# A change to a kernel

A Trainium2 kernel in raw Bass. Each change is traced through the code before it is run; then its result is given, and at the end why.

## The inputs

From the reference program:

~~~python
D_MODEL = 1024
BATCH = 1
SEQ = 512
DEPTH = 1
N_META = 16
BLOCK_Q = 128
A_HEADS = 8
A_HEAD_DIM = 64
A_WIDTH = A_HEADS * A_HEAD_DIM
IDX_HEADS = 8
IDX_DIM = 64
TOPK_MAX = 256
B_HEADS = 8
B_NOPE = 64
B_ROPE = 32
B_V = 64
B_WIDTH = B_HEADS * B_V
Q_LORA = 256
KV_LORA = 128
ROPE_THETA = 10000.0
REL_BUCKETS = 32
REL_MAX_DIST = 128
D_MIX = A_WIDTH + B_WIDTH
IN_SPLITS = (
    A_WIDTH,
    A_WIDTH,
    A_WIDTH,
    A_WIDTH,
    IDX_HEADS * IDX_DIM,
    IDX_DIM,
    IDX_HEADS,
    Q_LORA,
    KV_LORA,
    B_ROPE,
    B_WIDTH,
)
D_IN = sum(IN_SPLITS)
IN_OFFSETS = tuple(int(v) for v in np.cumsum(IN_SPLITS)[:-1])
ALPHA = (2.0 * DEPTH) ** 0.25
BETA = (8.0 * DEPTH) ** -0.25
LN_EPS = 1e-5
RMS_EPS = 1e-6
NEG = float(np.finfo(np.float32).min)
kernel_name = "hymba_dsa_mla_deepnorm"
_drawn_inputs = setup_inputs
def setup_inputs(seed: int = 0) -> dict:
    key = jax.random.key(seed)
    ks = jax.random.split(key, 16)
    f32 = jnp.float32
    nrm = lambda k, shape: jax.random.normal(k, shape, dtype=f32)
    return {
        "x": nrm(ks[0], (BATCH, SEQ, D_MODEL)),
        "meta_tokens": nrm(ks[1], (N_META, D_MODEL)),
        "ln_emb_g": 1.0 + 0.02 * nrm(ks[2], (D_MODEL,)),
        "ln_emb_b": 0.02 * nrm(ks[3], (D_MODEL,)),
        "w_in": nrm(ks[4], (DEPTH, D_MODEL, D_IN)) * D_MODEL ** -0.5,
        "w_uq": nrm(ks[5], (DEPTH, Q_LORA, B_HEADS * (B_NOPE + B_ROPE))) * Q_LORA ** -0.5,
        "q_norm_g": 1.0 + 0.02 * nrm(ks[6], (DEPTH, Q_LORA)),
        "w_ukv": nrm(ks[7], (DEPTH, KV_LORA, B_HEADS * (B_NOPE + B_V))) * KV_LORA ** -0.5,
        "kv_norm_g": 1.0 + 0.02 * nrm(ks[8], (DEPTH, KV_LORA)),
        "rel_bias": 0.2 * nrm(ks[9], (REL_BUCKETS, A_HEADS)),
        "w_out": nrm(ks[10], (DEPTH, D_MIX, D_MODEL)) * (D_MIX ** -0.5) * BETA,
        "ln_post_g": 1.0 + 0.02 * nrm(ks[11], (DEPTH, D_MODEL)),
        "ln_post_b": 0.02 * nrm(ks[12], (DEPTH, D_MODEL)),
    }
def setup_inputs(seed=0):
    import zlib
    import numpy as np
    out = dict(_drawn_inputs(seed))
    spreads = {}
    factors = {'ln_emb_g': 2.732,
     'ln_emb_b': 2.824,
     'q_norm_g': 8.0,
     'kv_norm_g': 8.0,
     'rel_bias': 8.0,
     'ln_post_g': 2.829,
     'ln_post_b': 2.887}
    for name, (base, spread) in spreads.items():
        noise = np.random.default_rng([zlib.crc32(name.encode()), seed]).standard_normal(out[name].shape)
        drawn = base * np.exp(spread * noise) if base else spread * noise
        out[name] = __import__('jax').numpy.asarray(drawn.astype(out[name].dtype))
    for name, factor in factors.items():
        out[name] = (out[name] * factor).astype(out[name].dtype)
    return out
~~~

## The kernel

This version passes the check below. Parts that the changes do not touch are left out, as marked.

~~~python
import math
from contextlib import ExitStack
import concourse.bass as bass
import concourse.mybir as mybir
import numpy as np
F32 = mybir.dt.float32
F32R = mybir.dt.float32r
BF16 = mybir.dt.bfloat16
ALU = mybir.AluOpType
ACT = mybir.ActivationFunctionType
AX_X = mybir.AxisListType.X
P = 128
D = 1024
DC = D // P
META = 16
NQ = 512
T = META + NQ
QT = NQ // P
TILES = [(4, META), (0, P), (1, P), (2, P), (3, P)]
HEADS = 8
HD = 64
PAIRS = HEADS // 2
ROPE = 32
QL = 256
KVL = 128
TOPK = 128
PICKED = TOPK - META
ROUNDS = PICKED // 8
SWAP = [*range(16, 32), *range(16)]
BUCKETS = 32
ALPHA = 2.0 ** 0.25
LN_EPS = 1e-5
RMS_EPS = 1e-6
SCALE_A = HD ** -0.5
SCALE_B = (HD + ROPE) ** -0.5
SCALE_W = HEADS ** -0.5
MASKED = float(2.0 ** 100)
FUTURE = -1e38
TAKEN = -3.4e38
QA, KA, VA, GA, QI, KI, WI, CQ, CKV, KPE, GB = 0, 512, 1024, 1536, 2048, 2560, 2624, 2632, 2888, 3016, 3048
CHUNKS = [(128 * j, min(128, T - 128 * j)) for j in range(5)]
KEYS = [r if j < QT else 2 * r for j, (t0, r) in enumerate(CHUNKS)]
NK = [META + 128 * (i + 1) for i in range(QT)]
POFF = [0, 144, 416, 816]
PW = 1344
SOFF = [800, 0, 1024, 272]
UNITS = [[3, 1, 0], [2]]
CO = [0, 512, 912, 1184, 1328]
IOFF = [896, 1024, 512, 0]
IW = 1280
VECW = 656
RING = 4
RAW = 3
BLOCKS = [("cq", 0), ("cq", 1), ("ckv", 0), ("kk", 0), ("qi", 0), ("qi", 1), ("gate", 0), ("gate", 1), ("qi", 2),
# ... lines 55 to 59 left out
EXTRA = [("out", 4), ("out", 5)]
NB = {b: n for n, b in enumerate(BLOCKS)}
UPQ = [(("uv", 0), 4), (("uqk", 2), 0), (("uqk", 2), 2), (("uqk", 2), 4)]
UPK = [(("uv", 0), 6), (("uv", 0), 7), (("uqk", 2), 6), (("uqk", 2), 7)]
SLOT, PREV = [], []
# ... lines 65 to 70 left out
    SLOT.append(_pos % RING)
    PREV.append(_owner.get(_pos % RING))
    _owner[_pos % RING] = len(SLOT) - 1
    _pos += 1
LOW_BY_DVE = [b in (("out", 0), ("out", 2), ("out", 4)) for b in BLOCKS]
FIRST_BLOCKS = 2
DIRECT = (0,)
HIGH_AT = [sum(2 if n in DIRECT else 1 for n in range(u + 1)) for u in range(DC)]
def last_reader(b):
    kind, n = BLOCKS[b]
    return {"ckv": ("ckv", 0, 1), "kk": ("kk", 0, 1),
            "uqpe": ("qpe", 1, 0), "uv": ("kn", 1, 1), "uqk": ("kn", 3, 1), "va": ("va", n // 2, 4),
            "ka": ("ka", n, 1), "out": ("out", n, 3)}.get(kind, (kind, n, 0))
def schedule():
    order, loaded = [], [0]
    def need(block, extra=0):
        while loaded[0] < len(BLOCKS) and (loaded[0] <= NB[block] or extra):
            prev = PREV[loaded[0]]
            if (prev is not None and ("J",) + last_reader(prev) not in order
                    or BLOCKS[loaded[0]] in EXTRA and ("S", 2 * HEADS - 1) not in order):
                assert loaded[0] > NB[block], (block, BLOCKS[prev])
                break
            extra -= loaded[0] > NB[block]
            order.append(("W", loaded[0]))
            loaded[0] += 1
    def job(kind, n=0, m=0, extra=1):
        block = {"cq": ("cq", 1), "ckv": ("ckv", 0), "kk": ("kk", 0), "qpe": ("uqpe", 0), "uv": ("uv", 0),
                 "qn": UPQ[n % PAIRS][0], "kn": UPK[n % PAIRS][0], "va": ("va", 2 * n + 1)}.get(kind, (kind, n))
        need(block)
        order.append(("J", kind, n, m))
        need(block, extra)
# ... lines 102 to 121 left out
    def pick(count):
        for _ in range(min(count, len(halves))):
            order.append(("TOPK", *halves.pop(0)))
# ... lines 125 to 218 left out
    for half in range(2):
# ... lines 220 to 236 left out
ORDER = schedule()
JOBS = [s[1:] for s in ORDER if s[0] == "J"]
NJ = {j: n for n, j in enumerate(JOBS)}
LAST_PIECES = [(0, 448), (448, 832), (832, D)]
TAIL = min(n for n, j in enumerate(JOBS) if j[0] == "out" and j[1] >= 4)
FRONT = range(NJ["uv", 0, 0], NJ["va", 0, 0] + 1)
def bank_of(j):
    if j in FRONT:
        n = (0, 2, 3, 1)[(j - FRONT[0]) % 4]
        return n if n >= 2 else (FRONT[0] + n) % 2
    if j >= TAIL:
        n = (j - TAIL) % 4
        return n if n >= 2 else (TAIL + n) % 2
    return j % 2
BANK = [bank_of(j) for j in range(len(JOBS))]
PRIOR = [max([i for i in range(j) if BANK[i] == BANK[j]], default=None) for j in range(len(JOBS))]
EMPTY = {"cq": (1, 0), "ckv": (1, 0), "kk": (4, 2), "qi": (1, 1), "gate": (1, 0), "qpe": (0, 2), "uv": (1, 0),
         "qn": (1, 1), "kn": (1, 1), "va": (1, 0), "qa": (2, 2), "ka": (4, 4), "out": (0, 1), "tq": (2, 0)}
BY_ACT, BY_DVE = [0], [0]
# ... lines 256 to 258 left out
BLOCK_OF = {"cq": lambda n, m: [("cq", 0), ("cq", 1)], "ckv": lambda n, m: [("ckv", 0)],
# ... lines 260 to 262 left out
MIXED = [s[1] for s in ORDER if s[0] == "MIX"]
LAST_JOB = [NJ[last_reader(_b)] for _b in range(len(BLOCKS))]
LAST_IN_JOB = max(n for n, j in enumerate(JOBS) if j[0] not in ("out", "tq"))
DROP_ROUNDS = (P - PICKED) // 8
TOPK_HALF = [lambda r: (3,), lambda r: (0, 1, 2) if r < DROP_ROUNDS else (1, 2)]
def topk_count(r, half):
    return 2 * sum(len(TOPK_HALF[half](n)) for n in range(r))
def build(nc, x, meta, ln_emb_g, ln_emb_b, rel_bias, ln_post_g, ln_post_b, weights, gains, onehot, cos_t,
          sin_t, out):
    vec_dram = nc.dram_tensor("bias_vector", (HEADS, VECW), F32, kind="Internal").ap()
    bias_dram = nc.dram_tensor("bias_by_distance", (HEADS, P, VECW), F32, kind="Internal").ap()
    ctx = ExitStack()
    with ctx:
        def sb(name, shape, dt=F32, into=None):
            return (into or ctx).enter_context(nc.sbuf_tensor(name, shape, dt))
        def sem(name):
            return ctx.enter_context(nc.semaphore(name))
        res = sb("res", [P, QT, D])
        hh = sb("hh", [P, DC, T], F32R)
        hl = sb("hl", [P, DC, T], F32R)
        raw = sb("raw", [P, RAW, DC, P])
        wh = sb("wh", [P, DC, RING * P], F32R)
# ... lines 285 to 305 left out
        mv = sb("mv", [P, 5, 2])
        rstd = sb("rstd", [P, 5])
# ... lines 308 to 313 left out
        gcol, bcol = gain[:, 0:DC], gain[:, DC:2 * DC]
# ... lines 315 to 334 left out
        bias = sb("bias", [P, 4, T], into=sparse)
# ... lines 336 to 352 left out
        ps_s = ctx.enter_context(nc.psum_tensor("ps_s", [P, 1536], F32))
        ps_t = ctx.enter_context(nc.psum_tensor("ps_t", [P, 1024], F32))
        ps_o = ctx.enter_context(nc.psum_tensor("ps_o", [P, 512], F32))
        ps_j = ctx.enter_context(nc.psum_tensor("ps_j", [P, 2, 512], F32))
        x_in = [sem(f"x_in{t}") for t in range(5)]
        par_in = sem("par_in")
# ... lines 359 to 361 left out
        raw_in = [sem(f"raw_in{s}") for s in range(RAW)]
# ... lines 363 to 368 left out
        made = sem("made")
        w_low = sem("w_low")
        w_low_dve = sem("w_low_dve")
        w_high = sem("w_high")
        w_high_dve = sem("w_high_dve")
        w_high_pool = sem("w_high_pool")
        xn_dve = sem("xn_dve")
        xn_act = sem("xn_act")
        first_in = [sem(f"first_in{b}") for b in range(FIRST_BLOCKS)]
        scaled = sem("scaled")
        res_done = sem("res_done")
        zeroed = sem("zeroed")
        stats = sem("stats")
        root = sem("root")
        xn_done = sem("xn_done")
        x_t = sem("x_t")
        h_aff = sem("h_aff")
        h_aff_act = sem("h_aff_act")
        h_high = sem("h_high")
# ... lines 388 to 392 left out
        meta_s = sem("meta_s")
# ... lines 394 to 398 left out
        vec_cp = sem("vec_cp")
# ... lines 400 to 437 left out
        def hbank(c):
            return (ps_s[:, 512:1024], ps_o[:, :], ps_t[:, 512:1024], ps_s[:, 1024:1536])[c % 4]
        def unit(u):
            i, a = u % 4, u // 4
            return (2 * i, 2 * i + 1), slice(META + 256 * a, META + 256 * a + 256)
        def ibank(h, u):
            w = (512, 512, 256)[u]
            if h % 2 == 0:
                return ps_s[:, 512 * u:512 * u + w]
            return ps_o[:, 0:w] if u == 2 else ps_t[:, 512 * u:512 * u + w]
        def job_bank(j):
            if BANK[j] >= 2:
                return ps_t[:, 512 * BANK[j] - 1024:512 * BANK[j] - 512]
            return ps_j[:, BANK[j], :]
        def vec_bank(n):
            return (ps_s[0:HEADS, 0:512], ps_t[0:HEADS, P:P + VECW - 512])[n]
        def mixed(low_, c):
            if c < 4:
                return (hl if low_ else hh)[:, c, 0:NQ]
            return (mbl if low_ else mbh)[:, c - 4, :]
        def cells(buf, b):
            kind = BLOCKS[b][0]
            rows = 4 if kind == "uqpe" else DC
            cols = {"kk": HD + ROPE + HEADS}.get(kind, P)
            return buf[:, 0:rows, 0:cols]
        def raw_of(b):
            return cells(raw[:, b % RAW, :, :], b)
        def ring_of(high, b):
            buf, slot = (wh if high else wl), SLOT[b]
            if slot >= RING:
                buf, slot = (wxh if high else wxl), slot - RING
            return cells(buf[:, :, slot * P:slot * P + P], b)
        def low_made(eng, b):
            eng.wait_ge(w_low, max(LOW_BY_DVE[:b + 1].count(False), FIRST_BLOCKS) + 4 - FIRST_BLOCKS)
            if any(LOW_BY_DVE[:b + 1]):
                eng.wait_ge(w_low_dve, LOW_BY_DVE[:b + 1].count(True))
        def slot_free(eng, b):
            if PREV[b] is not None:
                eng.wait_ge(job_mm, LAST_JOB[PREV[b]] + 1)
            if SLOT[b] >= RING:
                eng.wait_ge(s_min, 8 * HEADS)
        def high_made(eng, b):
            eng.wait_ge(w_high, b + 1 - FIRST_BLOCKS)
        def low_part(eng, b, done):
            high_made(eng, b)
            slot_free(eng, b)
            eng.tensor_tensor(ring_of(False, b), raw_of(b), ring_of(True, b).bitcast(F32),
                              ALU.subtract).then_inc(done, 1)
        def high_part(act, b):
            act.wait_ge(raw_in[b % RAW], 16 * (b // RAW + 1))
            slot_free(act, b)
            act.activation(ring_of(True, b), raw_of(b), ACT.Copy).then_inc(w_high, 1)
        def q_free(act, kind, n):
            if kind == "qi" and n >= 2:
                act.wait_ge(i_mm, 3 * (n - 1))
            if kind == "qa":
                act.wait_ge(i_mm, 3 * PAIRS)
                if n >= 2:
                    act.wait_ge(s_mm, 2 * (HEADS + 2 * n - 2))
        def k_free(act, n):
            if n:
                act.wait_ge(s_mm, 2 * (HEADS + 2 * n))
            else:
                act.wait_ge(s_mm, 2 * HEADS)
                act.wait_ge(job_mm, NJ["kn", PAIRS - 1, 1] + 1)
                act.wait_ge(rope_t, 2)
                act.wait_ge(low_dve, 3)
                act.wait_ge(kp, 5)
                act.wait_ge(qpe_in, 32 * PAIRS)
        block = ctx.enter_context(nc.Block())
        @block.sync
        def _(sp):
            sp.dma_start(x_meta, meta).then_inc(x_in[4], 16)
            def tile_in(t):
                sp.dma_start(res[:, t, :], x[0, t * P:(t + 1) * P, :]).then_inc(x_in[t], 16)
            tile_in(0)
            tile_in(1)
            sp.dma_start(gain[:, :], gains).then_inc(par_in, 16)
            sp.dma_start(rb[:, :], rel_bias).then_inc(par_in, 16)
            sp.dma_start(oh_sb, onehot).then_inc(oh_in, 16)
            tile_in(2)
            for half in range(2):
                c = slice(4 * half, 4 * half + 4)
                for b in range(FIRST_BLOCKS):
                    sp.dma_start(raw[:, b, c, :], weights[b, :, c, :]).then_inc(raw_in[b] if half else first_in[b], 16)
            tile_in(3)
            for b in range(FIRST_BLOCKS, len(BLOCKS)):
                if b >= RAW:
                    low_made(sp, b - RAW)
                sp.dma_start(raw_of(b), cells(weights[b], b)).then_inc(raw_in[b % RAW], 16)
                if b == 5:
                    sp.dma_start(cos_sb[:, :], cos_t).then_inc(tab_in, 16)
                    sp.dma_start(sin_sb[:, :], sin_t).then_inc(tab_in, 16)
                if b == 3:
                    sp.wait_ge(x_t, 1)
                    sp.dma_start(emb_g, ln_emb_g.partition_broadcast(P)).then_inc(emb_in, 16)
                    sp.dma_start(emb_b, ln_emb_b.partition_broadcast(P)).then_inc(emb_in, 16)
# ... lines 535 to 537 left out
            for t in range(QT - 1):
                sp.wait_ge(y_pool, t + 1)
                sp.dma_start(out[0, t * P:(t + 1) * P, :], res[:, t, :]).then_inc(y_out, 16)
            for n in (0, 2):
                a, b = LAST_PIECES[n]
                sp.wait_ge(y_done, n + 1)
                sp.dma_start(out[0, NQ - P:NQ, a:b], res[:, QT - 1, a:b]).then_inc(y_out, 16)
            sp.wait_ge(y_out, 16 * (QT + 2))
        @block.gpsimd
        def _(pool):
# ... lines 548 to 560 left out
            pool.affine_select(out=ci[:, NQ - P:NQ], in_=ci[:, NQ - P:NQ], compare_op=ALU.is_ge, fill=FUTURE,
                               base=0, pattern=[[-1, P]], channel_multiplier=1).then_inc(made, 1)
            for i in range(QT):
                last = mask[:, POFF[i] + NK[i] - 144:POFF[i] + NK[i]]
                pool.affine_select(out=last, in_=last, compare_op=ALU.is_ge, fill=MASKED, base=META,
                                   pattern=[[-1, 144]], channel_multiplier=1).then_inc(made, 1)
            def first_high(n):
                pool.wait_ge(raw_in[0] if n else first_in[0], 16)
                c = slice(4 * n, 4 * n + 4)
                pool.tensor_copy(wh[:, c, 0:P], raw[:, 0, c, :]).then_inc(w_high_pool, 1)
            first_high(0)
            first_high(1)
            for n in range(4):
                c = slice(2 * n, 2 * n + 2)
                pool.wait_ge(w_high_pool, n // 2 + 1)
                pool.wait_ge(w_high_dve, n // 2 + 1)
                pool.tensor_tensor(wl[:, c, 0:2 * P].rearrange("p c (b n) -> p b c n", b=2), raw[:, 0:2, c, :],
                                   wh[:, c, 0:2 * P].rearrange("p c (b n) -> p b c n", b=2).bitcast(F32),
                                   ALU.subtract).then_inc(w_low, 1)
            for stage, *arg in ORDER:
                if stage == "W":
                    if arg[0] > 1 and not LOW_BY_DVE[arg[0]]:
                        low_part(pool, arg[0], w_low)
                elif stage == "RES":
                    t = arg[0] // 2
                    pool.wait_ge(emb_in, 32)
                    pool.wait_ge(x_t, DC + 1)
                    if arg[0] % 2 == 0:
                        pool.tensor_tensor(res[:, t, :], res[:, t, :], emb_g, ALU.mult).then_inc(res_done, 1)
                    else:
                        pool.wait_ge(res_done, 2 * t + 1)
                        pool.tensor_tensor(res[:, t, :], res[:, t, :], emb_b, ALU.add).then_inc(res_done, 1)
                elif stage == "KPE":
                    k0, k1 = k_b[HD:HD + ROPE, 0, :], k_b[HD:HD + ROPE, 1, :]
# ... lines 595 to 597 left out
                    pool.wait_ge(tab_in, 32)
                    pool.tensor_tensor(k1, k1, cos_sb[HD:HD + ROPE, :], ALU.mult).then_inc(kp, 1)
                    pool.tensor_tensor(k0, k0, sin_sb[HD:HD + ROPE, :], ALU.mult).then_inc(kp, 1)
                    pool.wait_ge(kp, 3)
                    pool.tensor_tensor(k0, k0, k1, ALU.add).then_inc(kp, 1)
                    pool.wait_ge(kp, 4)
                    pool.tensor_copy(k1, k0).then_inc(kp, 1)
# ... lines 605 to 637 left out
                elif stage == "LNC" and arg[0] == QT - 2:
# ... lines 639 to 641 left out
                    pool.wait_ge(xn_done, t + 1)
                    pool.tensor_tensor(y, y, post_b, ALU.add).then_inc(y_pool, 1)
                elif stage == "LNC" and arg[0] < QT - 1:
                    t = arg[0]
                    y = res[:, t, :]
                    pool.wait_ge(post_in, 32)
                    pool.wait_ge(xn_done, t + 1)
                    pool.tensor_tensor(y, y, post_g, ALU.mult).then_inc(ln_pool, 1)
                    pool.wait_ge(ln_pool, t + 1)
                    pool.tensor_tensor(y, y, post_b, ALU.add).then_inc(y_pool, 1)
        @block.scalar
        def _(act):
            def spread_bias(h):
                src = bass.AP(bias_dram.tensor, h * P * VECW, [[VECW - 1, P], [1, T]])
                if h >= 4:
                    act.wait_ge(folded, QT * (h - 3))
                act.dma_start(bias[:, h % 4, :], src).then_inc(bias_in[h], 16)
            def deviation(n):
                t, r = TILES[n]
                act.wait_ge(stats, n + 1)
                act.activation(rstd[0:r, t:t + 1], mv[0:r, t, 1:2], ACT.Sqrt, bias=eps_ln[0:r, 0:1]).then_inc(root, 1)
            def normal(n, need):
                t, r = TILES[n]
                src = x_meta if t == 4 else res[:, t, :]
                act.wait_ge(shift, need)
                act.activation(src, src, ACT.Identity, bias=nmr[0:r, t:t + 1],
                               scale=rstd[0:r, t:t + 1]).then_inc(xn_act, 1)
            def high(u):
                chunks, s = unit(u)
                act.wait_ge(x_t, u + 2)
                for n, c in enumerate(chunks):
                    half = hbank(u)[:, 256 * n:256 * n + 256]
                    if u in DIRECT:
                        act.activation(hh[:, c, s], half, ACT.Identity, bias=bcol[:, c:c + 1],
                                       scale=gcol[:, c:c + 1]).then_inc(h_high, 1)
                    else:
                        act.activation(half, half, ACT.Identity, bias=bcol[:, c:c + 1],
                                       scale=gcol[:, c:c + 1]).then_inc(h_aff_act, 1)
                if u not in DIRECT:
                    act.wait_ge(h_aff_act, 2 * sum(n not in DIRECT for n in range(u + 1)))
                    act.activation(hh[:, chunks[0]:chunks[1] + 1, s], hbank(u).rearrange("p (c n) -> p c n", c=2),
                                   ACT.Copy).then_inc(h_high, 1)
            deviation(0)
            normal(0, 2)
            deviation(1)
            normal(1, 4)
            deviation(2)
            act.wait_ge(par_in, 32)
            high(0)
            deviation(3)
            high(1)
            high(2)
            deviation(4)
            high(3)
            high(4)
            high_part(act, 2)
            high(5)
            high(6)
            high(7)
            for stage, *arg in ORDER:
                if stage == "W":
                    if arg[0] >= 3:
                        high_part(act, arg[0])
                elif stage == "J":
# ... lines 706 to 710 left out
                    if kind == "cq":
                        act.activation(cq_t[:, n, :], bank, ACT.Copy).then_inc(job_act, 1)
                        act.wait_ge(job_act, BY_ACT[j + 1])
                        act.activation(cqh[:, n, :], cq_t[:, n, :], ACT.Square).then_inc(sq_high, 1)
                    elif kind == "ckv":
                        s = slice(264 * m, 264 * m + 264)
                        act.activation(ckv_t[:, s], bank[:, 0:264], ACT.Copy).then_inc(job_act, 1)
                        act.wait_ge(job_act, BY_ACT[j + 1])
                        act.activation(ckh[:, s], ckv_t[:, s], ACT.Square).then_inc(sq_high, 1)
                    elif kind == "kk":
                        for v in range(2):
                            act.activation(ki[HD * v:HD * v + HD, 0, 264 * m:264 * m + 264], bank[0:HD, 0:264],
                                           ACT.Copy).then_inc(job_act, 1)
                        act.activation(k_b[HD:HD + ROPE, 1, 264 * m:264 * m + 264], bank[HD:HD + ROPE, 0:264],
                                       ACT.Copy).then_inc(job_act, 1)
                        a, b = (META, 0) if m == 0 else (0, 264 - META)
                        act.activation(wit[:, b:b + 264 - a], bank[HD + ROPE:HD + ROPE + HEADS, a:264],
                                       ACT.Copy).then_inc(job_act, 1)
                    elif kind == "qi":
                        q_free(act, kind, n)
# ... lines 731 to 763 left out
                    elif kind == "tq":
                        k = n % 2
                        act.activation(pt[:, k, CO[2] + META:CO[2] + META + 256], bank[:, 0:256],
                                       ACT.Copy).then_inc(job_act, 1)
                        act.activation(pt[:, k, CO[3] + META:CO[3] + META + P], bank[:, 256:384],
                                       ACT.Copy).then_inc(job_act, 1)
                    elif kind == "ka":
                        k_free(act, n)
                        for e in range(2):
                            for v in range(2):
                                act.activation(ks[HD * v:HD * v + HD, e, v, 264 * m:264 * m + 264],
                                               bank[HD * e:HD * e + HD, 0:264], ACT.Copy).then_inc(job_act, 1)
                elif stage == "QPE":
                    n = arg[0]
# ... lines 778 to 789 left out
                    act.wait_ge(kp, 5)
                    act.wait_ge(qpe_in, 32 * PAIRS)
                    for h in range(3):
                        spread_bias(h)
                elif stage == "VEC":
                    act.wait_ge(vec_mm, 2)
                    for n in range(2):
                        w = (512, VECW - 512)[n]
                        act.activation(vec_sb[:, 512 * n:512 * n + w], vec_bank(n), ACT.Copy, scale=-1.0).then_inc(vec_cp, 1)
                    act.wait_ge(vec_cp, 2)
                    act.dma_start(vec_dram, vec_sb).then_inc(vec_out, 16)
                elif stage == "SS" and arg[0] == 0:
                    act.wait_ge(ss_mm, 1)
                    act.activation(rq, ps_s[:, 0:NQ], ACT.Sqrt, bias=eps_rms[:, 0:1], scale=1.0 / QL).then_inc(root, 1)
                elif stage == "SS":
                    act.wait_ge(ss_mm, 2)
                    for m in range(2):
                        act.activation(rkv[:, 264 * m:264 * m + 264], ps_s[:, 512 + 512 * m:776 + 512 * m], ACT.Sqrt,
                                       bias=eps_rms[:, 0:1], scale=1.0 / KVL).then_inc(root, 1)
                elif stage == "CAST" and arg[0] == 0:
                    for c in range(2):
                        act.wait_ge(normed, c + 1)
                        act.activation(cqh[:, c, :], cq_t[:, c, :], ACT.Copy).then_inc(low_act, 1)
                elif stage == "CAST":
                    act.wait_ge(normed, 3)
                    act.activation(ckh[:, :], ckv_t, ACT.Copy).then_inc(low_act, 1)
                elif stage == "WI":
                    act.wait_ge(wi_mm, 1)
                    act.activation(wi[:, :, :], ps_o[:, 0:QT * HEADS].rearrange("p (t h) -> p t h", t=QT),
                                   ACT.Copy, scale=SCALE_W).then_inc(wi_cp, 1)
                elif stage == "I":
                    h = arg[0]
# ... lines 822 to 854 left out
                elif stage == "LNB":
# ... lines 856 to 862 left out
                    if t == QT - 2:
                        act.wait_ge(centred, 2)
                        act.wait_ge(shift, 7 + 2 * t + 1)
                        y = res[:, t, :]
                        act.activation(y, y, ACT.Identity, scale=rstd[:, t:t + 1]).then_inc(xn_done, 1)
                    elif t < QT - 2:
                        act.wait_ge(shift, 7 + 2 * t + 2)
                        y = res[:, t, :]
                        act.activation(y, y, ACT.Identity, bias=nmr[:, t:t + 1], scale=rstd[:, t:t + 1]).then_inc(xn_done, 1)
        @block.vector
        def _(dve):
            dve.memset(eps_ln[:, :], LN_EPS).then_inc(eps, 1)
            dve.memset(eps_rms[:, :], RMS_EPS).then_inc(eps, 1)
            dve.wait_ge(eps, 2)
            def stat(n, half):
                t, r = TILES[n]
                src = x_meta if t == 4 else res[:, t, :]
                if half == 0:
                    dve.wait_ge(x_in[t], 16)
                dve.bn_stats(st[0:r, t, half, :], src[0:r, 512 * half:512 * half + 512]).then_inc(bn_s, 1)
                if half == 1:
                    dve.wait_ge(bn_s, 2 * n + 2)
                    dve.bn_aggr(mv[0:r, t, :], st[0:r, t, :, :].rearrange("p a b -> p (a b)")).then_inc(stats, 1)
            def inverse(n, done):
                t, r = TILES[n]
                dve.wait_ge(root, n + 1)
                dve.reciprocal(rstd[0:r, t:t + 1], rstd[0:r, t:t + 1]).then_inc(shift, 1)
                dve.wait_ge(shift, done)
                if n < 2:
                    dve.scalar_tensor_tensor(out=nmr[0:r, t:t + 1], in0=mv[0:r, t, 0:1], scalar=-1.0,
                                             in1=rstd[0:r, t:t + 1], op0=ALU.mult, op1=ALU.mult).then_inc(shift, 1)
                else:
                    dve.tensor_scalar(res[:, t, :], res[:, t, :], mv[:, t, 0:1], rstd[:, t:t + 1], ALU.subtract,
                                      ALU.mult).then_inc(xn_dve, 1)
            def first_high(n):
                dve.wait_ge(raw_in[1] if n else first_in[1], 16)
                c = slice(4 * n, 4 * n + 4)
                dve.tensor_copy(wh[:, c, P:2 * P], raw[:, 1, c, :]).then_inc(w_high_dve, 1)
            def low(u):
                chunks, s = unit(u)
                dve.wait_ge(h_high, HIGH_AT[u])
                if u in DIRECT:
                    for n, c in enumerate(chunks):
                        half = hbank(u)[:, 256 * n:256 * n + 256]
                        dve.tensor_scalar(half, half, gcol[:, c:c + 1], bcol[:, c:c + 1], ALU.mult,
                                          ALU.add).then_inc(h_aff, 1)
                    dve.wait_ge(h_aff, 2 * sum(n in DIRECT for n in range(u + 1)))
                c = slice(chunks[0], chunks[1] + 1)
                dve.tensor_tensor(hl[:, c, s], hbank(u).rearrange("p (c n) -> p c n", c=2), hh[:, c, s].bitcast(F32),
                                  ALU.subtract).then_inc(h_low, 1)
            stat(0, 0)
            stat(0, 1)
            stat(1, 0)
            inverse(0, 1)
            stat(1, 1)
            stat(2, 0)
            inverse(1, 3)
            stat(2, 1)
            stat(3, 0)
            inverse(2, 5)
            first_high(0)
            stat(3, 1)
            first_high(1)
            dve.wait_ge(par_in, 32)
            low(0)
            stat(4, 0)
            stat(4, 1)
            inverse(3, 6)
            low(1)
            inverse(4, 7)
            low(2)
            low(3)
            mt = iw[:, 1024:1024 + P].rearrange("p (c n) -> p c n", c=DC)
            pm = ps_t[:, 0:P].rearrange("p (c n) -> p c n", c=DC)
            dve.wait_ge(x_t, 1)
            dve.tensor_tensor(mt, pm, gcol[:, :].unsqueeze(2).broadcast_to((P, DC, META)), ALU.mult).then_inc(meta_s, 1)
            dve.wait_ge(meta_s, 1)
            dve.tensor_tensor(mt, mt, bcol[:, :].unsqueeze(2).broadcast_to((P, DC, META)), ALU.add).then_inc(meta_s, 1)
            dve.wait_ge(meta_s, 2)
            dve.tensor_copy(hh[:, :, 0:META], mt).then_inc(meta_s, 1)
            dve.wait_ge(meta_s, 3)
            dve.tensor_tensor(hl[:, :, 0:META], mt, hh[:, :, 0:META].bitcast(F32), ALU.subtract).then_inc(meta_s, 1)
            for u in range(4, DC):
                low(u)
            for buf, x, count in ((hh, 0, h_high), (hl, META, h_low)):
                dve.wait_ge(count, HIGH_AT[-1] if x == 0 else DC)
                dve.tensor_copy(ht[:, :, x:x + META], buf[:, :, T - META:T]).then_inc(tails, 1)
            for stage, *arg in ORDER:
                if stage == "W":
                    if LOW_BY_DVE[arg[0]]:
                        low_part(dve, arg[0], w_low_dve)
                elif stage == "J":
# ... lines 955 to 959 left out
                    if kind == "cq":
                        dve.wait_ge(job_act, BY_ACT[j + 1])
                        dve.tensor_tensor(cq_sq[:, n, :], cq_t[:, n, :], cq_t[:, n, :], ALU.mult).then_inc(squared, 1)
                        dve.wait_ge(squared, 2 * n + 1)
                        dve.wait_ge(sq_high, n + 1)
                        dve.tensor_tensor(cql[:, n, :], cq_sq[:, n, :], cqh[:, n, :].bitcast(F32),
                                          ALU.subtract).then_inc(squared, 1)
                    elif kind == "ckv":
                        s = slice(264 * m, 264 * m + 264)
                        dve.wait_ge(job_act, BY_ACT[j + 1])
                        dve.tensor_tensor(ckv_sq[:, s], ckv_t[:, s], ckv_t[:, s], ALU.mult).then_inc(squared, 1)
                        dve.wait_ge(squared, 4 + 2 * m + 1)
                        dve.wait_ge(sq_high, 2 + m + 1)
                        dve.tensor_tensor(ckl[:, s], ckv_sq[:, s], ckh[:, s].bitcast(F32),
                                          ALU.subtract).then_inc(squared, 1)
                    elif kind == "kk":
                        dve.wait_ge(job_act, BY_ACT[j] + 2)
# ... lines 977 to 1190 left out
                elif stage == "LNB":
# ... lines 1192 to 1206 left out
                    for a, b in LAST_PIECES:
                        y = res[:, t, a:b]
                        dve.scalar_tensor_tensor(out=y, in0=y, scalar=rstd[:, t:t + 1], in1=post_b[:, a:b],
                                                 op0=ALU.mult, op1=ALU.add).then_inc(y_done, 1)
        @block.tensor
        def _(pe):
            def busy(count):
                for _ in range(count):
                    pe.transpose(ps_j[:, 1, 0:P], ident[:, :], ident[:, :])
# ... lines 1216 to 1218 left out
            for c in range(DC):
                last = pe.transpose(ps_t[:, c * META:(c + 1) * META], x_meta[:, c * P:(c + 1) * P],
                                    ident[0:META, 0:META])
            last.then_inc(x_t, 1)
            pe.wait_ge(oh_in, 16)
            pe.wait_ge(par_in, 32)
            for n, (a, b) in enumerate([(0, 512), (512, VECW)]):
                pe.matmul(vec_bank(n), rb[:, :], oh_sb[:, a:b], start=True, stop=True).then_inc(vec_mm, 1)
            def spread(u):
                chunks, s = unit(u)
                if u >= 4:
                    pe.wait_ge(h_low, u - 3)
                for n, c in enumerate(chunks):
                    for k in range(2):
                        a = 256 * n + P * k
                        last = pe.transpose(hbank(u)[:, a:a + P], res[:, 2 * (u // 4) + k, c * P:(c + 1) * P], ident[:, :])
                last.then_inc(x_t, 1)
            def high(u):
                chunks, s = unit(u)
                a = 256 * (u // 4)
                pe.wait_ge(w_high_pool, u % 4 // 2 + 1)
                pe.wait_ge(w_high_dve, u % 4 // 2 + 1)
                for n, c in enumerate(chunks):
                    pe.wait_ge(h_high, HIGH_AT[u] - int(u in DIRECT and n == 0))
                    for k in range(2):
                        pe.matmul(ps_j[:, k, a:a + 256], wh[:, c, k * P:k * P + P], hh[:, c, s], start=c == 0, stop=False,
                                  skip_group_check=True)
                pe.wait_ge(w_low, u % 4 + 1)
                for c in chunks:
                    for k in range(2):
                        pe.matmul(ps_j[:, k, a:a + 256], wl[:, c, k * P:k * P + P], hh[:, c, s], start=False, stop=False,
                                  skip_group_check=True)
            def low(u):
                chunks, s = unit(u)
                a = 256 * (u // 4)
                pe.wait_ge(h_low, u + 1)
                for k in range(2):
                    for c in chunks:
                        last = pe.matmul(ps_j[:, k, a:a + 256], wh[:, c, k * P:k * P + P], hl[:, c, s], start=False,
                                         stop=c == DC - 1, skip_group_check=True)
                    if u == DC - 1:
                        last.then_inc(job_mm, 1)
            pe.wait_ge(xn_act, 2)
            pe.wait_ge(xn_dve, 1)
            spread(0)
            spread(1)
            spread(2)
            spread(3)
            high(0)
            high(1)
            low(0)
            high(2)
            low(1)
            high(3)
            pe.wait_ge(xn_dve, 3)
            spread(4)
            low(2)
            low(3)
            spread(5)
            high(4)
            spread(6)
            high(5)
            low(4)
            spread(7)
            high(6)
            low(5)
            high(7)
            low(6)
            low(7)
            pe.wait_ge(meta_s, 4)
            def passes(dst, weights, states, rows, flip=False, ready=None, part=(True, True)):
                (wa, wb), (ha, hb) = weights, states
                n, count = 0, 3 * len(rows)
                for r in rows:
                    if ready:
                        ready(r)
                    for w, h in ((wa, ha), (wa, hb), (wb, ha)):
                        a, b = (h(r), w(r)) if flip else (w(r), h(r))
                        last = pe.matmul(dst, a, b, start=n == 0 and part[0], stop=n == count - 1 and part[1])
                        n += 1
                return last
            def both(high, low_, f):
                return (lambda r: f(high, r)), (lambda r: f(low_, r))
            def output_part(n, m, start, end):
                high, low_, s = wh, wl, SLOT[NB["out", n]] * P
                if s >= RING * P:
                    high, low_, s = wxh, wxl, s - RING * P
                base = 4 if n < 4 else 0
                def ready(i):
                    pe.wait_ge(mix_h, MIXED.index(base + i) + 1)
                    pe.wait_ge(mix_l, MIXED.index(base + i) + 1 + int(base == 0 and i >= 2))
                dst = job_bank(NJ["out", n, m])[:, 0:256].rearrange("p (a n) -> p a n", a=2)
                return passes(dst, both(high, low_, lambda x, i: x[:, 2 * i:2 * i + 2, s:s + P]),
                              both(False, True, lambda x, i: mixed(x, base + i)[:, m * P:m * P + P]), range(start, end),
                              flip=True, ready=ready if n in (0, 4, 5) and m == 0 else None, part=(start == 0, end == 4))
            def bank_free(j):
                if PRIOR[j] is None and BANK[j] >= 2:
                    pe.wait_ge(i_add, 4 * HEADS)
                elif BANK[j] >= 2 and j >= TAIL > PRIOR[j]:
                    pe.wait_ge(t_act, 2 * HEADS)
                    pe.wait_ge(t_dve, 2 * HEADS)
                elif PRIOR[j] is not None:
                    pe.wait_ge(job_act, BY_ACT[PRIOR[j] + 1])
                    if BY_DVE[PRIOR[j] + 1]:
                        pe.wait_ge(job_dve, BY_DVE[PRIOR[j] + 1])
# ... lines 1324 to 1551 left out
def tables():
    half = BUCKETS // 2
    k = np.arange(VECW)
    dist = np.maximum(np.where(k <= T, NK[-1] - P - k, NK[-1] - P + VECW - k), 0)
    far = half + (np.log(np.maximum(dist, 1).astype(np.float32) / np.float32(half))
                  / np.float32(math.log(128 / half)) * np.float32(BUCKETS - half)).astype(np.int32)
    bucket = np.where(dist < half, dist, np.minimum(far, BUCKETS - 1))
    onehot = (np.arange(BUCKETS)[:, None] == bucket[None, :]).astype(np.float32)
    freq = np.float32(10000.0) ** (-np.arange(0, ROPE, 2, dtype=np.float32) / np.float32(ROPE))
    ang = np.arange(T, dtype=np.float32)[None, :] * freq.astype(np.float32)[:, None]
    cos, sin = np.cos(ang), np.sin(ang)
    return onehot, np.tile(np.concatenate([cos, cos]), (4, 1)), np.tile(np.concatenate([-sin, sin]), (4, 1))
NAMES = ["x", "meta_tokens", "ln_emb_g", "ln_emb_b", "rel_bias", "ln_post_g", "ln_post_b"]
def kernel(**inputs):
# ... lines 1566 to 1575 left out
    args = [nc.dram_tensor(n, a.shape, mybir.dt.from_np(a.dtype), kind="ExternalInput").ap()
            for n, a in arrays.items()]
    out = nc.dram_tensor("out", (1, NQ, D), F32, kind="ExternalOutput").ap()
# ... lines 1579 to 1582 left out
~~~

## The check

Each version is built for the chip and then run in the instruction-level simulator with its race detector on. The run must end, and the outputs must be finite and agree with the reference within bounds. A version can fail by a data race, a semaphore race, a deadlock, NaN or inf, wrong values, a read of memory that it has not written, or a refusal by the build. The simulator fills memory that was never written with NaN and refuses most reads of bytes that still belong to an earlier tile.

## Change 1, to the kernel above

~~~diff
--- before.py
+++ after.py
@@ -74,8 +74,7 @@
     _pos += 1
 LOW_BY_DVE = [b in (("out", 0), ("out", 2), ("out", 4)) for b in BLOCKS]
 FIRST_BLOCKS = 2
-DIRECT = (0,)
-HIGH_AT = [sum(2 if n in DIRECT else 1 for n in range(u + 1)) for u in range(DC)]
+GAIN_BY_DVE = [u in (1, 5, 7) for u in range(DC)]
 def last_reader(b):
     kind, n = BLOCKS[b]
     return {"ckv": ("ckv", 0, 1), "kk": ("kk", 0, 1),
@@ -372,6 +371,7 @@
         w_high = sem("w_high")
         w_high_dve = sem("w_high_dve")
         w_high_pool = sem("w_high_pool")
+        w_first_act = sem("w_first_act")
         xn_dve = sem("xn_dve")
         xn_act = sem("xn_act")
         first_in = [sem(f"first_in{b}") for b in range(FIRST_BLOCKS)]
@@ -477,7 +477,10 @@
             if SLOT[b] >= RING:
                 eng.wait_ge(s_min, 8 * HEADS)
         def high_made(eng, b):
-            eng.wait_ge(w_high, b + 1 - FIRST_BLOCKS)
+            if b == FIRST_BLOCKS:
+                eng.wait_ge(w_high_pool, 3)
+            else:
+                eng.wait_ge(w_high, b - FIRST_BLOCKS)
         def low_part(eng, b, done):
             high_made(eng, b)
             slot_free(eng, b)
@@ -520,7 +523,8 @@
                 c = slice(4 * half, 4 * half + 4)
                 for b in range(FIRST_BLOCKS):
                     sp.dma_start(raw[:, b, c, :], weights[b, :, c, :]).then_inc(raw_in[b] if half else first_in[b], 16)
-            tile_in(3)
+                if half == 0:
+                    tile_in(3)
             for b in range(FIRST_BLOCKS, len(BLOCKS)):
                 if b >= RAW:
                     low_made(sp, b - RAW)
@@ -564,19 +568,23 @@
                 last = mask[:, POFF[i] + NK[i] - 144:POFF[i] + NK[i]]
                 pool.affine_select(out=last, in_=last, compare_op=ALU.is_ge, fill=MASKED, base=META,
                                    pattern=[[-1, 144]], channel_multiplier=1).then_inc(made, 1)
-            def first_high(n):
-                pool.wait_ge(raw_in[0] if n else first_in[0], 16)
-                c = slice(4 * n, 4 * n + 4)
-                pool.tensor_copy(wh[:, c, 0:P], raw[:, 0, c, :]).then_inc(w_high_pool, 1)
-            first_high(0)
-            first_high(1)
-            for n in range(4):
+            def first_low(n):
                 c = slice(2 * n, 2 * n + 2)
-                pool.wait_ge(w_high_pool, n // 2 + 1)
-                pool.wait_ge(w_high_dve, n // 2 + 1)
                 pool.tensor_tensor(wl[:, c, 0:2 * P].rearrange("p c (b n) -> p b c n", b=2), raw[:, 0:2, c, :],
                                    wh[:, c, 0:2 * P].rearrange("p c (b n) -> p b c n", b=2).bitcast(F32),
                                    ALU.subtract).then_inc(w_low, 1)
+            pool.wait_ge(w_first_act, 1)
+            pool.wait_ge(w_high_dve, 1)
+            first_low(0)
+            first_low(1)
+            for b in range(FIRST_BLOCKS):
+                pool.wait_ge(raw_in[b], 16)
+                pool.tensor_copy(wh[:, 4:8, b * P:b * P + P], raw[:, b, 4:8, :]).then_inc(w_high_pool, 1)
+            pool.wait_ge(w_high_pool, 2)
+            first_low(2)
+            first_low(3)
+            pool.wait_ge(raw_in[2], 16)
+            pool.tensor_copy(ring_of(True, 2), raw_of(2)).then_inc(w_high_pool, 1)
             for stage, *arg in ORDER:
                 if stage == "W":
                     if arg[0] > 1 and not LOW_BY_DVE[arg[0]]:
@@ -666,36 +674,41 @@
                 act.wait_ge(shift, need)
                 act.activation(src, src, ACT.Identity, bias=nmr[0:r, t:t + 1],
                                scale=rstd[0:r, t:t + 1]).then_inc(xn_act, 1)
+            def gains_of(u):
+                act.wait_ge(x_t, u + 2)
+                for n, c in enumerate(unit(u)[0]):
+                    half = hbank(u)[:, 256 * n:256 * n + 256]
+                    act.activation(half, half, ACT.Identity, bias=bcol[:, c:c + 1],
+                                   scale=gcol[:, c:c + 1]).then_inc(h_aff_act, 1)
             def high(u):
                 chunks, s = unit(u)
-                act.wait_ge(x_t, u + 2)
-                for n, c in enumerate(chunks):
-                    half = hbank(u)[:, 256 * n:256 * n + 256]
-                    if u in DIRECT:
-                        act.activation(hh[:, c, s], half, ACT.Identity, bias=bcol[:, c:c + 1],
-                                       scale=gcol[:, c:c + 1]).then_inc(h_high, 1)
-                    else:
-                        act.activation(half, half, ACT.Identity, bias=bcol[:, c:c + 1],
-                                       scale=gcol[:, c:c + 1]).then_inc(h_aff_act, 1)
-                if u not in DIRECT:
-                    act.wait_ge(h_aff_act, 2 * sum(n not in DIRECT for n in range(u + 1)))
-                    act.activation(hh[:, chunks[0]:chunks[1] + 1, s], hbank(u).rearrange("p (c n) -> p c n", c=2),
-                                   ACT.Copy).then_inc(h_high, 1)
+                if GAIN_BY_DVE[u]:
+                    act.wait_ge(h_aff, 2 * GAIN_BY_DVE[:u + 1].count(True))
+                else:
+                    act.wait_ge(h_aff_act, 2 * GAIN_BY_DVE[:u + 1].count(False))
+                act.activation(hh[:, chunks[0]:chunks[1] + 1, s], hbank(u).rearrange("p (c n) -> p c n", c=2),
+                               ACT.Copy).then_inc(h_high, 1)
             deviation(0)
             normal(0, 2)
             deviation(1)
             normal(1, 4)
             deviation(2)
+            act.wait_ge(first_in[0], 16)
+            act.activation(wh[:, 0:4, 0:P], raw[:, 0, 0:4, :], ACT.Copy).then_inc(w_first_act, 1)
             act.wait_ge(par_in, 32)
+            gains_of(0)
             high(0)
+            high(1)
             deviation(3)
-            high(1)
+            gains_of(2)
             high(2)
+            gains_of(3)
             deviation(4)
             high(3)
+            gains_of(4)
             high(4)
-            high_part(act, 2)
             high(5)
+            gains_of(6)
             high(6)
             high(7)
             for stage, *arg in ORDER:
@@ -793,6 +806,7 @@
                         spread_bias(h)
                 elif stage == "VEC":
                     act.wait_ge(vec_mm, 2)
+                    act.wait_ge(meta_s, 1)
                     for n in range(2):
                         w = (512, VECW - 512)[n]
                         act.activation(vec_sb[:, 512 * n:512 * n + w], vec_bank(n), ACT.Copy, scale=-1.0).then_inc(vec_cp, 1)
@@ -892,21 +906,19 @@
                     dve.scalar_tensor_tensor(out=nmr[0:r, t:t + 1], in0=mv[0:r, t, 0:1], scalar=-1.0,
                                              in1=rstd[0:r, t:t + 1], op0=ALU.mult, op1=ALU.mult).then_inc(shift, 1)
                 else:
-                    dve.tensor_scalar(res[:, t, :], res[:, t, :], mv[:, t, 0:1], rstd[:, t:t + 1], ALU.subtract,
-                                      ALU.mult).then_inc(xn_dve, 1)
-            def first_high(n):
-                dve.wait_ge(raw_in[1] if n else first_in[1], 16)
-                c = slice(4 * n, 4 * n + 4)
-                dve.tensor_copy(wh[:, c, P:2 * P], raw[:, 1, c, :]).then_inc(w_high_dve, 1)
+                    for x in (0, 512):
+                        part = res[:, t, x:x + 512]
+                        dve.tensor_scalar(part, part, mv[:, t, 0:1], rstd[:, t:t + 1], ALU.subtract,
+                                          ALU.mult).then_inc(xn_dve, 1)
+            def gains_of(u):
+                dve.wait_ge(x_t, u + 2)
+                for n, c in enumerate(unit(u)[0]):
+                    half = hbank(u)[:, 256 * n:256 * n + 256]
+                    dve.tensor_scalar(half, half, gcol[:, c:c + 1], bcol[:, c:c + 1], ALU.mult,
+                                      ALU.add).then_inc(h_aff, 1)
             def low(u):
                 chunks, s = unit(u)
-                dve.wait_ge(h_high, HIGH_AT[u])
-                if u in DIRECT:
-                    for n, c in enumerate(chunks):
-                        half = hbank(u)[:, 256 * n:256 * n + 256]
-                        dve.tensor_scalar(half, half, gcol[:, c:c + 1], bcol[:, c:c + 1], ALU.mult,
-                                          ALU.add).then_inc(h_aff, 1)
-                    dve.wait_ge(h_aff, 2 * sum(n in DIRECT for n in range(u + 1)))
+                dve.wait_ge(h_high, u + 1)
                 c = slice(chunks[0], chunks[1] + 1)
                 dve.tensor_tensor(hl[:, c, s], hbank(u).rearrange("p (c n) -> p c n", c=2), hh[:, c, s].bitcast(F32),
                                   ALU.subtract).then_inc(h_low, 1)
@@ -920,18 +932,25 @@
             stat(2, 1)
             stat(3, 0)
             inverse(2, 5)
-            first_high(0)
+            dve.wait_ge(first_in[1], 16)
+            dve.tensor_copy(wh[:, 0:4, P:2 * P], raw[:, 1, 0:4, :]).then_inc(w_high_dve, 1)
+            dve.wait_ge(par_in, 32)
+            gains_of(1)
             stat(3, 1)
-            first_high(1)
-            dve.wait_ge(par_in, 32)
             low(0)
+            low(1)
             stat(4, 0)
             stat(4, 1)
             inverse(3, 6)
-            low(1)
+            low(2)
             inverse(4, 7)
-            low(2)
             low(3)
+            gains_of(5)
+            low(4)
+            gains_of(7)
+            low(5)
+            low(6)
+            low(7)
             mt = iw[:, 1024:1024 + P].rearrange("p (c n) -> p c n", c=DC)
             pm = ps_t[:, 0:P].rearrange("p (c n) -> p c n", c=DC)
             dve.wait_ge(x_t, 1)
@@ -942,10 +961,8 @@
             dve.tensor_copy(hh[:, :, 0:META], mt).then_inc(meta_s, 1)
             dve.wait_ge(meta_s, 3)
             dve.tensor_tensor(hl[:, :, 0:META], mt, hh[:, :, 0:META].bitcast(F32), ALU.subtract).then_inc(meta_s, 1)
-            for u in range(4, DC):
-                low(u)
             for buf, x, count in ((hh, 0, h_high), (hl, META, h_low)):
-                dve.wait_ge(count, HIGH_AT[-1] if x == 0 else DC)
+                dve.wait_ge(count, DC)
                 dve.tensor_copy(ht[:, :, x:x + META], buf[:, :, T - META:T]).then_inc(tails, 1)
             for stage, *arg in ORDER:
                 if stage == "W":
@@ -1236,10 +1253,13 @@
             def high(u):
                 chunks, s = unit(u)
                 a = 256 * (u // 4)
-                pe.wait_ge(w_high_pool, u % 4 // 2 + 1)
-                pe.wait_ge(w_high_dve, u % 4 // 2 + 1)
-                for n, c in enumerate(chunks):
-                    pe.wait_ge(h_high, HIGH_AT[u] - int(u in DIRECT and n == 0))
+                if u % 4 < 2:
+                    pe.wait_ge(w_first_act, 1)
+                    pe.wait_ge(w_high_dve, 1)
+                else:
+                    pe.wait_ge(w_high_pool, 2)
+                pe.wait_ge(h_high, u + 1)
+                for c in chunks:
                     for k in range(2):
                         pe.matmul(ps_j[:, k, a:a + 256], wh[:, c, k * P:k * P + P], hh[:, c, s], start=c == 0, stop=False,
                                   skip_group_check=True)
@@ -1262,28 +1282,29 @@
             pe.wait_ge(xn_dve, 1)
             spread(0)
             spread(1)
+            pe.wait_ge(xn_dve, 2)
             spread(2)
             spread(3)
             high(0)
             high(1)
             low(0)
+            low(1)
             high(2)
-            low(1)
             high(3)
-            pe.wait_ge(xn_dve, 3)
+            low(2)
+            pe.wait_ge(xn_dve, 6)
             spread(4)
-            low(2)
+            spread(5)
             low(3)
-            spread(5)
+            spread(6)
             high(4)
-            spread(6)
+            spread(7)
+            low(4)
             high(5)
-            low(4)
-            spread(7)
+            low(5)
             high(6)
-            low(5)
+            low(6)
             high(7)
-            low(6)
             low(7)
             pe.wait_ge(meta_s, 4)
             def passes(dst, weights, states, rows, flip=False, ready=None, part=(True, True)):
~~~

### Trace

1. Hunks in order.
 - `DIRECT` and `HIGH_AT` go; `GAIN_BY_DVE` is true for units 1, 5, 7.
 - New semaphore `w_first_act`.
 - `high_made`: block 2 waits `w_high_pool` 3, later blocks `w_high` b−2.
 - SP: `tile_in(3)` moves between the two weight halves.
 - Pool: `first_low`, copies into `wh[:, 4:8, 0:256]`, copy of block 2; `w_low`, `w_high_pool`.
 - ACT: `gains_of` and `high` on `hbank(u)`; copy into `wh[:, 0:4, 0:P]`; `high_part(act, 2)` removed.
 - ACT VEC: adds a wait `meta_s` 1.
 - DVE: normalisation in two halves (`xn_dve` doubles), `gains_of`, `low` waits `h_high` u+1.
 - DVE order: one `wh` copy; the meta block moves behind `low(7)`; the tail waits `DC`.
 - PE `high`: new weight waits.
 - PE order: new `xn_dve` waits, `ps_j` groups reordered.

2. `xn_dve`. `TILES` maps n=2,3,4 to tiles 1,2,3. `inverse(2, 5)` gives 1 (columns 0:512 of tile 1) and 2 (512:1024). `inverse(3, 6)` gives 3, 4; `inverse(4, 7)` gives 5, 6. Is the unchanged `pe.wait_ge(xn_dve, 1)` still enough? `spread(0)` reads chunks 0,1 (columns 0:256) and `spread(1)` chunks 2,3 (256:512) of tiles 0 and 1, all inside the first half. Tile 0 is covered by `xn_act` 2. `spread(2)` and `spread(3)` read 512:1024 behind `xn_dve` 2. `spread(4..7)` read tiles 2,3 behind `xn_dve` 6. The two halves are disjoint, and both follow `dve.wait_ge(shift, done)`, whose counts are unchanged.

3. Gain counts. ACT runs `gains_of` for 0,2,3,4,6, so `h_aff_act` reaches 2,4,6,8,10. The waits `2 * GAIN_BY_DVE[:u + 1].count(False)` give u=0: 2, u=2: 4, u=3: 6, u=4: 8, u=6: 10. DVE runs 1,5,7, so `h_aff` reaches 2,4,6, and the waits are 2,4,6. `high` runs once per unit in order 0..7, so `h_high` is u+1 after unit u and ends at 8 = `DC`. Both engines wait `par_in` 32 before the first use of `gcol`.

4. PSUM hand-over per bank. The chain is PE `spread(u)` (`x_t` u+2), gains, ACT `high(u)`, DVE `low(u)` behind `h_high` u+1, then PE `spread(u+4)` behind `h_low` u+1. Unit 1: DVE writes `ps_o` after `x_t` 3, ACT reads after `h_aff` 2, DVE reads after `h_high` 2. Unit 5 reuses `ps_o`: `spread(5)` waits `h_low` 2, DVE gains wait `x_t` 7. Unit 7 uses `ps_s[:, 1024:1536]`: `spread(7)` waits `h_low` 4, gains wait `x_t` 9, ACT waits `h_aff` 6. The Trainium skill, PSUM — Partial Sum Buffer, makes any two engines on one bank and quadrant at once a collision, reads included. Here every link is a semaphore on the producing instruction, and the four `hbank` slices are four different banks. The in-place fp32 PSUM writes by ACT and DVE are legal.

5. Bank 0 of `ps_t`. It holds `pm` (columns 0:128) and `vec_bank(1)` (128:272). DVE now reads `pm` late. Can that meet ACT's VEC read? Only the first meta instruction reads `pm`, and VEC now waits `meta_s` 1. Can it meet PE's `vec_bank(1)` matmul? DVE has already seen `x_t` 9. The Trainium skill, TensorE: Matmul & The Clock Gate, states that matmuls finish in program order, so that write is done. Later PE work stands behind `pe.wait_ge(meta_s, 4)`.

6. Accumulation in `ps_j`. `start=c == 0` fires in `high(0)` and in `high(4)`. By the PSUM rule, the second start clears the written-bits of the whole bank, columns 0:256 included. Does any matmul with a=0 follow `high(4)`? The order is `low(2)`, `spread(4)`, `spread(5)`, `low(3)`, `spread(6)`, `high(4)`. All of `high(0..3)` and `low(0..3)` come earlier. In each half the first matmul is the starting one: `low(0)` follows `high(0)`, `low(4)` follows `high(4)`. All 24 products per half remain.

7. First weights. Chunks 0:4 of `wh` come from ACT (block 0, behind `first_in[0]` 16) and DVE (block 1, behind `first_in[1]` 16). Pool waits `w_first_act` 1 and `w_high_dve` 1 before `first_low(0)` and `first_low(1)`, which also orders its reads of `raw[:, 0:2, 0:4]`. Chunks 4:8 come from Pool behind `raw_in[0]` and `raw_in[1]` 16, and `pool.wait_ge(w_high_pool, 2)` precedes `first_low(2)` and `first_low(3)`. PE units 0,1,4,5 read chunks 0..3 behind the two first semaphores; units 2,3,6,7 read chunks 4..7 behind `w_high_pool` 2. The third increment is issued only after Pool itself has seen 2, so the value 2 has one meaning. `wl` reads wait `w_low` u%4+1, matching `first_low(u%4)`. All operands are SBUF.

8. Reuse of `raw`. Block 3 lands in slot 0 after `low_made(sp, 0)`: max(1,2)+2 = 4. `w_low` 4 means all four `first_low` are complete, and they followed the ACT, DVE and Pool copies. Block 4 also waits for 4. Block 5 waits for 3+2 = 5, the `low_part` of block 2, which follows `w_high_pool` 3. The waits on `raw_in[0..2]` 16 therefore precede the next increments.

9. The removed `high_part(act, 2)` took with it `raw_in[2]` 16, `slot_free` and one `w_high` increment. Pool repeats the first. For the second: in the old order ACT ran it before `high(5)`, while `job_mm` first rises in `low(7)`, so a wait there would have hung. Hence `PREV[2]` is None and the slot is below `RING` and apart from those of blocks 0 and 1. For the third: `high_part(act, 3)` now gives `w_high` 1, and `high_made` asks 3−2 = 1; block 10 gives and asks 8. PE's weight waits in the job loop are left out.

10. Cycles. DVE `gains_of(1)` needs `x_t` 3, which needs `xn_dve` 1, issued earlier. ACT `high(1)` needs those gains. `deviation(3)` needs `stats` 4 from `stat(3, 1)`, next on DVE. `inverse(3, 6)` needs `root` 4, given after `high(1)`. `deviation(4)` needs `stat(4, 1)`, which sits behind `low(1)` and `h_high` 2 only. `inverse(4, 7)` follows `low(2)` (`h_high` 3, given before `deviation(4)`), so `xn_dve` 6 arrives without `spread(4)`. PE `high(3)` needs `h_high` 4, which follows `deviation(4)` and needs nothing later from PE. `gains_of(5)` needs `x_t` 7, and `spread(5)` precedes PE `low(3)`. `gains_of(7)` needs `spread(7)`, behind `high(4)`, which needs only `x_t` 6 on ACT. PE `high(5)` needs `h_aff` 4, issued before `gains_of(7)`. Pool's waits rest on DMAs and the two early copies. `meta_s` 1 needs `h_high` 8, finished before ACT enters `ORDER`. No cycle forms. `tile_in(3)` keeps its own `x_in[3]`.

11. Weighing. No printed line yields a race, a wrong count, a cycle or an illegal operand. The riskiest new access is DVE's late read of `pm` in the bank that ACT's VEC stage reads, closed by `act.wait_ge(meta_s, 1)`. Next comes the bit clear in `high(4)`, closed by `low(3)` standing before it. The residual risk lies in the left-out job loop. The version is expected to pass.

Verdict before the run: it passes the check (chance of passing: 88 in 100).

### Result

The version passed the check. It also gave the right result on a Trainium2 chip.

## Why change 1 passed

A near version failed with a data race:

~~~text
PsumBankConflict: PSUM bank conflict (core 0): Activation READ(ps_t) and the earlier DVE READ(ps_t) both use PSUM bank 3, partitions 0-31, and nothing orders them: the earlier instruction is DVE instruction #46 and engine Activation is only synchronized with DVE instructions through #45.
Prior Instruction I-1406 : DVE TensorTensor wait:S[x_t]>=1 out=[dt.float32@iw_set+1024:[[1280, 128], [1, 128]]] in=[dt.float32@ps_t_set:[[1024, 128], [1, 128]], dt.float32@gain_set:[[19, 128], [1, 8], [0, 16]]] op=AluOpType.mult  update:S[meta_s]++1
[cut]
~~~

From that version to this one:

~~~diff
--- before.py
+++ after.py
@@ -807,4 +807,5 @@
                 elif stage == "VEC":
                     act.wait_ge(vec_mm, 2)
+                    act.wait_ge(meta_s, 1)
                     for n in range(2):
                         w = (512, VECW - 512)[n]
~~~

The weakest place was the first bank of `ps_t`, bank 3 in the message because `ps_s` fills three banks before it. It holds `pm` (columns 0:128) and `vec_bank(1)` (columns 128:272, partitions 0:8). The Trainium skill, PSUM — Partial Sum Buffer, states that two engines on one bank and quadrant collide, reads against reads and disjoint columns included; the message applies the same rule.

The change moves the meta block behind `low(7)`. Counting DVE instructions from the first `memset`, `low(7)` is number 45 and `dve.tensor_tensor(mt, pm, ...)` is number 46, the message's I-1406. In the near version ACT knew DVE only through #45, likely by `job_mm`, which PE raises in `low(7)` after `h_low` 8; ACT's job waits are left out. The ACT read is likely VEC's copy from `vec_bank(1)`. In the original kernel the meta block stood before `low(4)` to `low(7)`, so that chain likely covered it.

`act.wait_ge(meta_s, 1)` restores the order: the first `meta_s` increment sits on the one instruction that reads `pm`, and the other three touch SBUF alone. The wait closes no cycle, since that instruction depends on `h_high` 8, which ACT issues before entering `ORDER`. The near version on a chip: not run.

The trace in hindsight. Step 5 decided it: it put `pm` and `vec_bank(1)` in one bank and named `act.wait_ge(meta_s, 1)`, the line whose absence the near version's run confirms as a bank conflict. Step 10 is false in "sits behind `low(1)` and `h_high` 2 only": `stat(4, 0)` also waits for `x_in[3]` 16, the moved `tile_in(3)`; that DMA waits on no engine, so no cycle follows. Step 9 inferred `PREV[2]` and the slot of block 2 from the old order, the `SLOT` lines being partly left out. The pass settles that inference and the doubt over PE's left-out weight waits in the job loop.

To carry over. When a change moves one engine's PSUM read later in its queue, list every other engine's access to the same bank and quadrant, reads and other columns included, and check that a semaphore chain still reaches the moved instruction, since the old order may have rested on a later instruction of that queue.
